# A change to a kernel

A Trainium2 kernel in Tile for eight cores. Each change is traced through the code before it is run; then its result is given, and at the end why.

## The inputs

From the reference program:

~~~python
D_MODEL = 1024
BATCH = 1
SEQ = 512
DEPTH = 2
MIX_WIDTH = D_MODEL
CONV_WIDTH = MIX_WIDTH // 2
CONV_GROUPS = 8
CONV_K = 3
RET_HEADS = 4
RET_WIDTH = MIX_WIDTH - CONV_WIDTH
RET_HEAD_DIM = RET_WIDTH // RET_HEADS
CHUNK = 128
D_FF = 4 * D_MODEL
ROPE_BASE = 10000.0
EPS = 1e-6
N_MOD = 6
IN_SIZES = (CONV_WIDTH, CONV_WIDTH, CONV_WIDTH, RET_WIDTH, RET_WIDTH, RET_WIDTH, RET_WIDTH)
IN_COLS = sum(IN_SIZES)
IN_SPLITS = [int(s) for s in np.cumsum(IN_SIZES)[:-1]]
kernel_name = "hybrid_shortconv_retention_adaln_trunk"
_drawn_inputs = setup_float32
def setup_float32(seed: int = 0) -> dict:
    key = jax.random.key(0)
    ks = jax.random.split(key, 14)
    f32 = jnp.float32
    x = jax.random.normal(ks[0], (BATCH, SEQ, D_MODEL), f32)
    c = jax.random.normal(ks[1], (BATCH, D_MODEL), f32)
    norm1_g = 1.0 + 0.05 * jax.random.normal(ks[2], (DEPTH, D_MODEL), f32)
    w_in = jax.random.normal(ks[3], (DEPTH, D_MODEL, IN_COLS), f32) * D_MODEL ** -0.5
    conv_w = jax.random.normal(ks[4], (DEPTH, CONV_K, CONV_WIDTH), f32) * CONV_K ** -0.5
    ret_norm_g = 1.0 + 0.05 * jax.random.normal(ks[5], (DEPTH, RET_WIDTH), f32)
    w_out = jax.random.normal(ks[6], (DEPTH, MIX_WIDTH, D_MODEL), f32) * MIX_WIDTH ** -0.5
    norm2_g = 1.0 + 0.05 * jax.random.normal(ks[7], (DEPTH, D_MODEL), f32)
    w_up = jax.random.normal(ks[8], (DEPTH, D_MODEL, D_FF), f32) * D_MODEL ** -0.5
    w_down = jax.random.normal(ks[9], (DEPTH, D_FF, D_MODEL), f32) * D_FF ** -0.5
    w_ada = jax.random.normal(ks[10], (DEPTH, D_MODEL, N_MOD * D_MODEL), f32) * (0.5 * D_MODEL ** -0.5)
    b_ada = 0.02 * jax.random.normal(ks[11], (DEPTH, N_MOD * D_MODEL), f32)
    final_g = 1.0 + 0.05 * jax.random.normal(ks[12], (D_MODEL,), f32)
    return {"x": x, "c": c, "norm1_g": norm1_g, "w_in": w_in, "conv_w": conv_w,
            "ret_norm_g": ret_norm_g, "w_out": w_out, "norm2_g": norm2_g,
            "w_up": w_up, "w_down": w_down, "w_ada": w_ada, "b_ada": b_ada,
            "final_g": final_g}
def setup_float32(seed=0):
    import zlib
    import numpy as np
    out = dict(_drawn_inputs(seed))
    spreads = {}
    factors = {'ret_norm_g': 5.365}
    for name, (base, spread) in spreads.items():
        noise = np.random.default_rng([zlib.crc32(name.encode()), seed]).standard_normal(out[name].shape)
        drawn = base * np.exp(spread * noise) if base else spread * noise
        out[name] = __import__('jax').numpy.asarray(drawn.astype(out[name].dtype))
    for name, factor in factors.items():
        out[name] = (out[name] * factor).astype(out[name].dtype)
    return out
def setup_inputs():
    return {k: jnp.asarray(v).astype(jnp.bfloat16) for k, v in setup_float32(0).items()}
~~~

## The kernel

This version passes the check below. Parts that the changes do not touch are left out, as marked.

~~~python
import math
import numpy as np
import concourse.bass as bass
from concourse import mybir
BF = mybir.dt.bfloat16
F32 = mybir.dt.float32
ALU = mybir.AluOpType
ACT = mybir.ActivationFunctionType
P = 128
MM = 0.068
D = 1024
# ... lines 12 to 21 stand in the diff
        "w_out": (None, None, CORES),
        "w_up": (None, None, CORES),
        "w_down": (None, CORES, None),
    }
def _tables():
# ... lines 27 to 36 left out
    const = np.concatenate([np.eye(P), rot, cos, sin], 1).astype(ml_dtypes.bfloat16)
    lg = np.log1p(-np.exp2(-5.0 - np.arange(4)))
    j = np.arange(P)[:, None]
    i = np.arange(P)[None, :]
    dec = np.zeros((4, P, 4, P))
# ... lines 42 to 59 stand in the diff
    def slot(self, tag):
        rec = {"tag": tag, "readers": []}
        return rec
    def add(self, eng, dur, fn, deps, prio, alloc=None, reads=()):
        norm = []
        for d in deps:
            if d is None:
                continue
            t, lat = d if isinstance(d, tuple) else (d, None)
            if lat is None:
                lat = self.SAME[eng] if t.eng == eng else (0.22 if t.eng == "ACT" else 0.14)
            norm.append((t, lat))
        t = Task(len(self.tasks), eng, dur, fn, norm, prio, alloc)
        for rec in reads:
            rec["readers"].append(t)
        self.tasks.append(t)
        return t
    def order(self, nbufs):
# ... lines 78 to 83 stand in the diff
        now = {e: 0.0 for e in todo}
        def ready(t):
            at = 0.0
            for d, lat in t.deps:
                if d.end is None:
                    return None
                at = max(at, d.end + lat)
            if t.alloc is not None:
                u = users[t.alloc["tag"]]
                if len(u) >= nbufs[t.alloc["tag"]]:
                    old = u[-nbufs[t.alloc["tag"]]]
                    for r in old["readers"]:
                        if r.end is None:
                            return None
                        at = max(at, r.end + 0.14)
            return at
        while left:
            best = None
            for e, lst in todo.items():
# ... lines 103 to 108 stand in the diff
                        continue
                    st = max(at, now[e])
                    key = (st, at if e == "DMA" else t.prio, t.idx)
                    if pick is None or key < pick[0]:
                        pick = (key, t, st)
                    if e == "SP":
                        break
                if pick is not None and (best is None or pick[2] < best[2]):
# ... lines 117 to 123 stand in the diff
            if not todo[e]:
                del todo[e]
            left -= 1
        return sorted(self.tasks, key=lambda t: (t.start, t.idx))
def kernel(tc, ins, outs):
# ... lines 129 to 132 left out
    const_d = nc.inline_tensor(const_np, name="tab_const")
    dec_d = nc.inline_tensor(dec_np, name="tab_dec")
    role_d = nc.inline_tensor(role_np, name="tab_role")
    x, w_in = ins["x"], ins["w_in"]
    from contextlib import ExitStack
    es = ExitStack()
    with es:
        res = es.enter_context(tc.sbuf_pool(name="res", bufs=1))
        wk = es.enter_context(tc.sbuf_pool(name="wk", bufs=3))
        pp = es.enter_context(tc.psum_pool(name="pp", bufs=8))
        def R(shape, dt, name, tag=None):
            return res.tile(shape, dt, name=name, tag=tag or name)
        def W(shape, dt, tag):
            return wk.tile(shape, dt, name=tag, tag=tag, bufs=BUFS.get(tag, 2))
        def PS(tag, name):
            return pp.tile([P, 512], F32, name=name, tag=tag, bufs=NBUFS[tag])
        def PSB(tag, name):
            return pp.tile([P, 1024], BF, name=name, tag=tag, bufs=NBUFS[tag])
# ... lines 151 to 154 left out
        pid_v = nc.vector.partition_id()
        ones = R([P, P], BF, "ones")
        nc.vector.memset(ones[:], 1.0)
        onesm = R([P, P], BF, "onesm")
# ... lines 159 to 165 stand in the diff
        bpad = R([P, 4, P], BF, "bpad")
        nc.vector.memset(bpad[:], 0.0)
        pbuf = [R([P, 2 + T], BF, f"pbuf{l}") for l in range(2)]
        for l in range(2):
            nc.vector.memset(pbuf[l][:, 0:2], 0.0)
        const = R([P, 1280], BF, "const")
        ident = const[:, 0:128]
# ... lines 173 to 175 left out
        crow = R([8, P], BF, "crow")
        xo = R([P, NC, P], BF, "xo")
        V2 = R([32, P], BF, "V2")
        role = R([P, 2], F32, "role")
        dec = R([P, 4, P], BF, "dec")
        was = [R([P, 8, P], BF, f"was{m}", tag=f"xw{m}") for m in range(2)]
        win = [[R([P, 8, P], BF, f"win0_{m}") for m in range(4)], [None] * 4]
# ... lines 183 to 185 left out
        wdn = [R([P, 4, D], BF, "wdn0"), None]
        wa2 = R([P, 8, 768], BF, "wa2")
        mb = R([P, 8, 4], F32, "mb")
        mc = R([P, 8, 6], F32, "mc")
        yall = [[R([P, 8, P], BF, f"yall{l}_{c}") for c in range(NC)] for l in range(2)]
        h2all = [[R([P, 8, P], BF, f"h2all{l}_{c}") for c in range(NC)] for l in range(2)]
# ... lines 192 to 198 stand in the diff
        VT = R([P, 16], F32, "VT")
        own = {}
        st = {}
        plan = Plan()
# ... lines 203 to 211 stand in the diff
            return (t, 1.0)
# ... lines 213 to 226 stand in the diff
            for q in range(n):
                L["win", l, m] = load(1.46 / n, dma(lambda q=q: win[l][m][:, q * s_:(q + 1) * s_, :], w_in[l][q * s_ * P:(q + 1) * s_ * P, bass.ds(offs[m], P)].rearrange("(k p) c -> p k c", p=P)), deps)
        load_win(0, 0, 2)
# ... lines 230 to 235 stand in the diff
        load(0.01, dma(lambda: V2[7:13, :], ins["conv_w"][:, :, bass.ds(head * 128, P)].rearrange("l k p -> (l k) p")))
        L["vs"] = load(0.05, dma(lambda: role[:], role_d[bass.ds(pid, 1)].rearrange("o p b -> p (o b)")))
        for hh in range(2):
            L["tab"] = load(0.4, dma(lambda hh=hh: const[:, 256 + 512 * hh:768 + 512 * hh], const_d[:, 256 + 512 * hh:768 + 512 * hh]))
# ... lines 240 to 247 left out
        def load_wup(l):
            for k in range(8):
                L["wup", l] = load(0.4, dma(lambda k=k: wup[l][:, k, :], ins["w_up"][l][k * P:(k + 1) * P, :]))
        def load_wdn(l, deps=()):
            for k in range(4):
                for hh in range(2):
# ... lines 254 to 259 stand in the diff
        def bcast(dst, src, pat, dur, deps, prio, kind="repeat"):
            def fn():
                sem = free_sems.pop(0)
                d = dst()
                inc = own["cc"].remote_dma_broadcast_einops(d, src(), remote_sem=sem, **{kind: pat})
                own["cc"].wait_inc(sem, inc, acquire=[d])
# ... lines 266 to 268 left out
        AG = "R p f -> S p R f"
        PE, DVE, ACTE = "PE", "DVE", "ACT"
        add = plan.add
# ... lines 272 to 278 stand in the diff
            sidx[0] += 1
            d = {}
            def f_sq():
                d["sq"] = W([P, P], BF, "sq")
                act(d["sq"][:], src(), ACT.Square)
            t1 = add(ACTE, 0.2, f_sq, dep, prio)
            rec = plan.slot(tag)
# ... lines 286 to 288 left out
            t2 = add(PE, MM, f_mm, [t1], prio, alloc=rec)
# ... lines 290 to 296 left out
        def ln_ms(key, prio, tag="misc"):
# ... lines 298 to 309 left out
        def expo(d, name, dt, scale, dep, prio):
            def fn():
                d[name] = W([P, P], dt, name)
                act(d[name][:], d["ln"][:], ACT.Exp, scale=scale)
            return add(ACTE, 0.2, fn, [dep], prio)
        def rcol(key, prio, tag="misc"):
# ... lines 316 to 328 left out
        d0 = {}
        rx = plan.slot("misc")
        def f():
            d0["px"] = PSB("misc", "px")
            for c in range(NC):
                nc.tensor.transpose(d0["px"][:, c * P:(c + 1) * P], xo[:, c, :], ident)
        t_px = add(PE, 0.45, f, [L["xo"], L["const0"]], 0, alloc=rx)
        t_xres = add(DVE, 0.6, lambda: vec.tensor_copy(xres[:].rearrange("p c t -> p (c t)"), d0["px"][:, 0:512]), [t_px], 0.5, reads=[rx])
        rc_ = plan.slot("misc")
        def f():
            d0["pc"] = PSB("misc", "pc")
            nc.tensor.transpose(d0["pc"][:, 0:8], crow[:], ident[0:8, 0:8])
# ... lines 341 to 343 left out
        def f():
            act(ce[:], d0["pc"][:, 0:8], ACT.Exp, scale=-1.0)
            act(ce[:], ce[:], ACT.Ln, bias=1.0)
# ... lines 347 to 354 stand in the diff
            for m in (1, 0):
                for k in range(8):
                    mm(d0["pa"][:, m:m + 1], was[m][:, k, :], cact[:, k:k + 1], k == 0, k == 7)
# ... lines 358 to 388 stand in the diff
            rec = plan.slot("misc")
            prev = t_cact
            for m in range(nt):
# ... lines 392 to 399 left out
            def f():
                d["src"] = R([P, nt], F32, "src_" + name)
                vec.tensor_copy(d["src"][:], d["ps"][:, 0:nt])
# ... lines 403 to 419 left out
            def f():
                d["pt"] = PSB("misc", "pbt")
                for m in range(4):
                    nc.tensor.transpose(d["pt"][:, m * P:(m + 1) * P], bpad[:, m, :], ident)
# ... lines 424 to 427 left out
        def pick(full, n, name):
            o = R([P, n], F32, name)
            def f():
                vec.tensor_copy(o[:].rearrange("p (m o) -> p m o", o=1), full[:].rearrange("p r m -> p (r m)").rearrange("p (m j) -> p m j", j=8)[:, :, bass.ds(pid_v, 1)])
# ... lines 432 to 458 stand in the diff
        t_ob = add(DVE, 0.1, fpick, [r_mb], 11)
        t_mb = add(DVE, 0.1, lambda: vec.scalar_tensor_tensor(out=a2_0[:], in0=ob[:, 2:3], scalar=1.0, in1=VT[:, 2:3], op0=ALU.add, op1=ALU.mult), [t_ob, t_vt], 11)
        own["g1", 0], own["g2", 0], own["a2", 0] = ob[:, 0:1], ob[:, 3:4], a2_0[:]
# ... lines 462 to 466 left out
        def load_win1(m):
            first = [True]
            for q in range(4):
# ... lines 470 to 476 stand in the diff
        load_wout(1)
        load_wup(1)
        for k in range(4):
            for hh in range(2):
# ... lines 481 to 487 stand in the diff
        oc, fpick = pick(mc, 6, "own_c")
        ac = R([P, 2], F32, "a_1")
        t_oc = add(DVE, 0.1, fpick, [r_mc], P_C)
        def f():
            vec.scalar_tensor_tensor(out=ac[:, 0:1], in0=oc[:, 1:2], scalar=1.0, in1=VT[:, 1:2], op0=ALU.add, op1=ALU.mult)
            vec.scalar_tensor_tensor(out=ac[:, 1:2], in0=oc[:, 4:5], scalar=1.0, in1=VT[:, 3:4], op0=ALU.add, op1=ALU.mult)
        t_mc = add(DVE, 0.2, f, [t_oc, t_vt], P_C)
# ... lines 495 to 503 stand in the diff
        def IN(l, c):
            p = prio_of(l, c, 0)
            d = {}
            st["in", l, c] = d
            rq, rg = plan.slot("in"), plan.slot("in")
            h = h1[l][c]
            lo = l == 0
            got = rcv["h1", l, c]
# ... lines 512 to 520 left out
            def f():
                d["pvg"] = PS("in", "pvg")
                for k in range(8):
                    mm(d["pvg"][:, 128:256], win[l][3][:, k, :], h[:, k, :], k == 0, lo and k == 7)
            t = add(PE, 8 * MM, f, [got, L["win", l, 3]], p + 0.1, alloc=rg)
# ... lines 526 to 532 stand in the diff
                    act(d["qk"][:].rearrange("p a b -> p (a b)"), d["pqk"][:, 0:256], ACT.Copy)
                d["t_qk"] = add(ACTE, 0.27, f, [tq], p + 0.3, reads=[rq])
                def f():
# ... lines 536 to 545 stand in the diff
                t_rms = expo(dl, "rms", BF, 0.5, tl, p)
                t_r = expo(dl, "r", F32, -0.5, tl, p)
                dc, t_rc = rcol(key, p + 0.2)
                br, t_br = own["bin"]
                def f():
                    for m in range(2):
                        mm(d["pqk"][:, m * P:(m + 1) * P], br[:, m, :], dl["rms"][:], False, m == 1)
                tq = add(PE, 2 * MM, f, [tq, t_rms, t_br], p + 0.15)
                def f():
                    mm(d["pvg"][:, 128:256], br[:, 3, :], dl["rms"][:], False, False)
                    mm(d["pvg"][:, 0:128], dl["rms"][:], br[:, 2, :], False, True)
                tv = add(PE, 2 * MM, f, [tv, t_rms, t_br], p + 0.25)
                def f():
                    d["qk"] = W([P, 2, P], BF, "qk")
                    vec.tensor_tensor(out=d["qk"][:], in0=d["pqk"][:, 0:256].rearrange("p (a b) -> p a b", a=2), in1=dl["r"][:].unsqueeze(1).to_broadcast([P, 2, P]), op=ALU.mult)
                d["t_qk"] = add(DVE, 0.34, f, [tq, t_r], p + 0.3, reads=[rq])
                def f():
# ... lines 563 to 572 stand in the diff
            rp = plan.slot("pr")
            def f():
                d["pr"] = PS("pr", "pr")
                mm(d["pr"][:, 0:256], rotm, d["qk"][:].rearrange("p a b -> p (a b)"), True, True)
            t_rot = add(PE, 2 * MM, f, [d["t_qk"]], p, alloc=rp)
            def f():
                d["t1"] = W([P, 2, P], BF, "t1")
                vec.tensor_tensor(out=d["t1"][:], in0=d["qk"][:], in1=cosT[:, c * P:(c + 1) * P].unsqueeze(1).to_broadcast([P, 2, P]), op=ALU.mult)
            t1 = add(DVE, 0.2, f, [d["t_qk"], L["tab"]], p)
            def f():
                d["t2"] = W([P, 2, P], BF, "t2")
                vec.tensor_tensor(out=d["t2"][:], in0=d["pr"][:, 0:256].rearrange("p (a b) -> p a b", a=2), in1=sinT[:, c * P:(c + 1) * P].unsqueeze(1).to_broadcast([P, 2, P]), op=ALU.mult)
            t2 = add(DVE, 0.34, f, [t_rot, L["tab"]], p, reads=[rp])
            def f():
                kr[l][c] = R([P, 2, P], BF, f"qkr{l}_{c}")
                vec.tensor_tensor(out=kr[l][c][:], in0=d["t1"][:], in1=d["t2"][:], op=ALU.add)
# ... lines 589 to 592 left out
            def f():
                d["psc"] = PS("misc", "psc")
                for j in range(c + 1):
                    mm(d["psc"][:, j * P:(j + 1) * P], kr[l][j][:, 1, :], kr[l][c][:, 0, :], True, True)
            t = add(PE, (c + 1) * MM, f, [done["k", l, j] for j in range(c + 1)], p + 0.3, alloc=rsc)
            def f():
                d["sT"] = W([P, 512], BF, "sT")
                vec.tensor_tensor(out=d["sT"][:, 0:n], in0=d["psc"][:, 0:n], in1=dec[:].rearrange("p b i -> p (b i)")[:, 512 - n:512], op=ALU.mult)
            t = add(DVE, 0.07 + 0.133 * (c + 1), f, [t, L["dec"]], p + 0.3, reads=[rsc])
            def f():
                for j in range(c + 1):
                    mm(d["pr"][:, 256:384], vv[l][j][:], d["sT"][:, j * P:(j + 1) * P], j == 0, j == c)
            t_o = add(PE, (c + 1) * MM, f, [t] + [done["v", l, j] for j in range(c + 1)], p + 0.5)
            def f():
                d["osq"] = W([P, P], BF, "osq")
                act(d["osq"][:], d["pr"][:, 256:384], ACT.Square)
            t = add(ACTE, 0.16, f, [t_o], p + 0.5, reads=[rp])
            t_var = add(PE, MM, lambda: mm(d["pr"][:, 384:512], onesm[:], d["osq"][:], True, True), [t], p + 0.6)
            def f():
                d["rstd"] = W([P, P], F32, "rstd")
                act(d["rstd"][:], d["pr"][:, 384:512], ACT.Ln, bias=epst[:, 0:1])
            t = add(ACTE, 0.25, f, [t_var], p + 0.6, reads=[rp])
            t_rstd = add(ACTE, 0.2, lambda: act(d["rstd"][:], d["rstd"][:], ACT.Exp, scale=-0.5), [t], p + 0.6)
            def f():
                d["e"] = W([P, P], F32, "ge")
                act(d["e"][:], d["g"][:], ACT.Exp, scale=-1.0)
            t = add(ACTE, 0.2, f, [d["t_g"]], p + 0.4)
# ... lines 620 to 642 stand in the diff
            t = add(DVE, 0.2, f, [t_o, t_g1], p + 0.6, reads=[rp])
            t = add(DVE, 0.2, lambda: vec.tensor_tensor(out=d["tmp"][:], in0=d["tmp"][:], in1=d["rstd"][:], op=ALU.mult), [t, t_rstd], p + 0.6)
            def f():
                d["y"] = W([P, P], BF, "y")
                vec.tensor_tensor(out=d["y"][:], in0=d["tmp"][:], in1=d["G2"][:], op=ALU.add)
            t = add(DVE, 0.2, f, [t, t_g2], p + 0.6)
            rcv["y", l, c] = bcast(lambda: yall[l][c][:], lambda: d["y"][:], AG, 0.73, [t], p + 0.6)
        def send_x(l, c, key, scale, dst, t, deps, p):
            d = {}
            def f():
                d["hs"] = W([P, P], BF, "hs")
                vec.tensor_scalar(out=d["hs"][:], in0=xres[:, c, :], scalar1=scale, scalar2=None, op0=ALU.mult)
# ... lines 655 to 658 left out
        def OUT(l, c):
            p = prio_of(l, c, 3)
            d = {}
            rec = plan.slot("misc")
            def f():
                d["po"] = PS("misc", "pout")
                for k in range(8):
                    mm(d["po"][:, 0:P], wout[l][:, k, :], yall[l][c][:, k, :], k == 0, k == 7)
# ... lines 667 to 672 stand in the diff
            d = {}
            st["u", l, c] = d
            rec = plan.slot("ff")
            t = None
            for m in range(4):
                def f(m=m):
                    if m == 0:
                        d["pu"] = PS("ff", "pu")
                    for k in range(8):
                        mm(d["pu"][:, m * P:(m + 1) * P], wup[l][:, k, m * P:(m + 1) * P], h2all[l][c][:, k, :], k == 0 and m == 0, False)
# ... lines 683 to 689 stand in the diff
                for m in range(4):
                    mm(d["pu"][:, m * P:(m + 1) * P], br[:, m, :], dl["rms"][:], False, m == 3)
            t = add(PE, 4 * MM, f, [t, t_rms, t_br], p)
            d["t_u"] = []
            for hh in range(2):
                sl = slice(hh * 256, hh * 256 + 256)
# ... lines 696 to 705 left out
        def DN(l, c):
            p = prio_of(l, c, 7)
            d = st["u", l, c]
            td = []
            for hh in range(2):
                rec = plan.slot("ff")
                t = None
                for q in range(2):
                    def f(hh=hh, q=q):
                        if q == 0:
                            d["pd", hh] = PS("ff", "pd")
                        for m in (2 * q, 2 * q + 1):
                            g = hh * 4 + m
# ... lines 719 to 739 stand in the diff
            t = add(DVE, 0.34, f, [rcv["rs", l, c]], p)
            def f():
                d["s2"] = W([P, 2, P], F32, "s2")
                vec.tensor_tensor(out=d["s2"][:], in0=d["s1"][:, 0:2, :], in1=d["s1"][:, 2:4, :], op=ALU.add)
            t = add(DVE, 0.25, f, [t], p)
            def f():
                d["s3"] = W([P, P], F32, "s3")
                vec.tensor_tensor(out=d["s3"][:], in0=d["s2"][:, 0, :], in1=d["s2"][:, 1, :], op=ALU.add)
            t = add(DVE, 0.2, f, [t], p)
# ... lines 749 to 782 stand in the diff
            with tc.manual_schedule():
                for t in tasks:
                    if t.fn is not None:
                        t.fn()
~~~

## The check

Each version is built for the chip and then run in the instruction-level simulator with its race detector on. The run must end, and the outputs must be finite and agree with the reference within bounds. A version can fail by a data race, a semaphore race, a deadlock, NaN or inf, wrong values, a read of memory that it has not written, or a refusal by the build. The simulator fills memory that was never written with NaN and refuses most reads of bytes that still belong to an earlier tile. Tile gives a tile its slot at its first write; tiles of one tag take their slots in the order in which the code first writes them, while other ready work may be reordered; a deadlock over slots is found when the kernel is built.

## Change 1, to the kernel above

~~~diff
--- before.py
+++ after.py
@@ -12,10 +12,11 @@
 T = 512
 NC = 4
 EPS = 1e-6
-BUFS = {"hs": 4, "y": 3, "r": 3, "sq": 4, "row": 4, "r2": 4, "rms": 3, "ln": 3, "rc": 4, "gt": 3, "qk": 3, "G1": 3, "G2": 3}
+BUFS = {"hs": 4, "y": 3, "r": 2, "sq": 4, "row": 4, "r2": 3, "rms": 3, "ln": 3, "rc": 4, "gt": 3, "qk": 3, "G1": 3, "G2": 3}
 NBUFS = {"in": 2, "pr": 2, "ff": 2, "misc": 2}
 BASE = (10.0, 40.0)
 STEP = 7.0
+MIX = 0.3
 CORES = ("core_a", "core_b", "hbm")
 def input_shard_spec():
     return {
@@ -42,18 +43,19 @@
     for h in range(4):
         for b in range(4):
             diff = 128 * (3 - b) + i - j
-            dec[h, :, b, :] = np.where(diff >= 0, np.exp(lg[h] * np.maximum(diff, 0)), 0.0) * d ** -0.5
+            dec[h, :, b, :] = np.where(diff >= 0, np.exp(lg[h] * np.maximum(diff, 0)), 0.0) * d ** -0.5 / 128.0
     role = np.zeros((8, P, 2), np.float32)
     role[4:, :, 0] = 1.0
     role[:4, :, 1] = 1.0
     return const, dec.astype(ml_dtypes.bfloat16), role
 class Task:
-    __slots__ = ("eng", "dur", "fn", "deps", "prio", "alloc", "start", "end", "idx")
+    __slots__ = ("eng", "dur", "fn", "deps", "prio", "alloc", "at", "start", "end", "idx")
     def __init__(self, idx, eng, dur, fn, deps, prio, alloc):
         self.idx, self.eng, self.dur, self.fn, self.deps, self.prio, self.alloc = idx, eng, dur, fn, deps, prio, alloc
         self.start = self.end = None
+        self.at = prio
 class Plan:
-    SAME = {"PE": 0.0, "DVE": 0.12, "ACT": 0.15, "POOL": 0.05, "SP": 0.0, "DMA": 0.0}
+    SAME = {"PE": 0.0, "DVE": 0.12, "ACT": 0.15, "POOL": 0.05, "SP": 0.0, "DMA": 0.0, "CLOCK": 0.0}
     def __init__(self):
         self.tasks = []
         self.slots = {}
@@ -78,6 +80,15 @@
         free = {}
         users = {tag: [] for tag in nbufs}
         todo = {}
+        succ = {}
+        for t in self.tasks:
+            for dep, lat in t.deps:
+                succ.setdefault(dep, []).append((t, lat))
+        tail = {}
+        for t in reversed(self.tasks):
+            tail[t] = t.dur + max([lat + tail[n] for n, lat in succ.get(t, [])], default=0.0)
+        for t in self.tasks:
+            t.prio = MIX * t.prio - (1.0 - MIX) * tail[t]
         for t in self.tasks:
             todo.setdefault(t.eng, []).append(t)
         left = len(self.tasks)
@@ -103,6 +114,8 @@
                 pick = None
                 for t in lst:
                     at = ready(t)
+                    if e == "CLOCK":
+                        at = t.at
                     if at is None:
                         if e == "SP":
                             break
@@ -117,7 +130,7 @@
                     best = (e, pick[1], pick[2])
             e, t, st = best
             t.start, t.end = st, st + t.dur
-            now[e] = t.end
+            now[e] = t.end if e != "CLOCK" else 0.0
             if t.alloc is not None:
                 users[t.alloc["tag"]].append(t.alloc)
             todo[e].remove(t)
@@ -159,7 +172,7 @@
         nc.vector.memset(onesm[:], 1.0 / 128.0)
         epst = R([P, 1], F32, "epst")
         nc.vector.memset(epst[:], EPS)
-        stat = R([P, 20 * P], BF, "stat")
+        stat = R([P, 16 * P], BF, "stat")
         nc.vector.memset(stat[:], 0.0)
         zrow = R([P, 1280], BF, "zrow")
         nc.gpsimd.memset(zrow[:], 0.0)
@@ -192,7 +205,8 @@
         rs = [[R([P, 8, P], BF, f"rs{l}_{c}") for c in range(NC)] for l in range(2)]
         h1 = [[R([P, 8, P], BF, f"h1_{l}_{c}") for c in range(NC)] for l in range(2)]
         fin = [R([P, 8, P], BF, f"fin{c}") for c in range(NC)]
-        shared = [mb[:], mc[:], stat[:]]
+        ssall = [R([P, 8, 1], F32, f"ssall{c}") for c in range(NC)]
+        shared = [mb[:], mc[:], stat[:]] + [t[:] for t in ssall]
         for group in (*yall, *h2all, *rs, *h1, fin):
             shared += [t[:] for t in group]
         xres = R([P, NC, P], F32, "xres")
@@ -203,9 +217,21 @@
         free_sems = []
         own_cols = bass.ds(pid * 128, P)
         loads = []
+        pace = [0.0, 0.0]
+        last_pe = [None]
+        gate_info = mybir.DependencyInfo(mybir.DependencyClass.Sync, mybir.DependencyReason.DATA)
         def load(dur, fn, deps=()):
             if len(loads) >= 8:
                 deps = (*deps, (loads[-8], 0.9))
+            if pace[1]:
+                pace[0] += pace[1]
+                gate = plan.add("CLOCK", 0.0, None, [], pace[0])
+                deps = (*deps, gate)
+                plain = fn
+                def fn():
+                    inst = plain()
+                    if last_pe[0] is not None:
+                        tc.add_manual_dep(inst.ins, last_pe[0].ins.name, gate_info, reason="paces the weight loads")
             q = plan.add("SP", 0.46, fn, deps, 0)
             t = plan.add("DMA", dur, None, [(q, 0.7)], 0)
             loads.append(t)
@@ -213,14 +239,20 @@
         def dma(dst, src):
             return lambda: nc.sync.dma_start(out=dst(), in_=src)
         L = {}
-        L["const0"] = load(0.18, dma(lambda: const[:, 0:256], const_d[:, 0:256]))
-        L["crow"] = load(0.02, dma(lambda: crow[:], ins["c"][0].rearrange("(k p) -> k p", p=P)))
+        V1 = R([32, P], BF, "V1")
+        wa_v = ins["w_ada"][0].rearrange("(k p) (m c) -> p k m c", p=P, m=6)
+        def load_a(dur, fn):
+            q = plan.add("ACT", 0.06, fn, [], -100)
+            return (plan.add("DMA", dur, None, [(q, 1.2)], 0), 1.0)
+        def dma_a(dst, src):
+            return lambda: nc.scalar.dma_start(out=dst(), in_=src)
         L["xo"] = load(0.73, dma(lambda: xo[:], x[0, :, own_cols].rearrange("(n p) d -> p n d", p=P)))
-        wa_v = ins["w_ada"][0].rearrange("(k p) (m c) -> p k m c", p=P, m=6)
+        L["const0"] = load_a(0.18, dma_a(lambda: const[:, 0:256], const_d[:, 0:256]))
+        L["crow"] = load_a(0.02, dma_a(lambda: crow[:], ins["c"][0].rearrange("(k p) -> k p", p=P)))
         for m in (1, 0):
             L["was", m] = load(1.46, dma(lambda m=m: was[m][:], wa_v[:, :, m, own_cols]))
-        load(0.01, dma(lambda: V2[0:2, :], ins["norm1_g"][:, own_cols]))
-        L["v0"] = load(0.01, dma(lambda: V2[13:15, :], ins["b_ada"][0].rearrange("(m c) -> m c", m=6)[0:2, own_cols]))
+        load(0.01, dma(lambda: V1[0:1, :], ins["norm1_g"][0:1, own_cols]))
+        L["v0"] = load(0.01, dma(lambda: V1[1:3, :], ins["b_ada"][0].rearrange("(m c) -> m c", m=6)[0:2, own_cols]))
         offs = [pid * 128 + 512 + hi * 512, pid * 128 + 1024 + hi * 512, pid * 128 + 2048, pid * 128 + hi * 2560]
         def load_win(l, m, n, deps=()):
             s_ = 8 // n
@@ -230,6 +262,7 @@
         load_win(0, 1, 2)
         load_win(0, 3, 2)
         load_win(0, 2, 2)
+        load(0.01, dma(lambda: V2[0:2, :], ins["norm1_g"][:, own_cols]))
         load(0.01, dma(lambda: V2[2:4, :], ins["norm2_g"][:, own_cols]))
         load(0.01, dma(lambda: V2[4:5, :], ins["final_g"][own_cols].rearrange("(o p) -> o p", o=1)))
         load(0.01, dma(lambda: V2[5:7, :], ins["ret_norm_g"][:, bass.ds(head * 128, P)]))
@@ -254,6 +287,7 @@
                     L["wdn", l] = load(0.4, dma(lambda k=k, hh=hh: wdn[l][:, k, 512 * hh:512 * hh + 512], ins["w_down"][l][k * P:(k + 1) * P, 512 * hh:512 * hh + 512]), deps)
         load_wout(0)
         load_wup(0)
+        pace[0], pace[1] = 20.0, 0.75
         load_wdn(0)
         for k in range(8):
             L["wa2"] = load(0.6, dma(lambda k=k: wa2[:, k, :], ins["w_ada"][1][k * P:(k + 1) * P, bass.ds(pid * 768, 768)]))
@@ -272,7 +306,7 @@
         act = nc.scalar.activation
         vec = nc.vector
         def mm(o, lhsT, rhs, start, stop):
-            nc.tensor.matmul(o, lhsT, rhs, start=start, stop=stop)
+            last_pe[0] = nc.tensor.matmul(o, lhsT, rhs, start=start, stop=stop)
         sidx = [0]
         def stats(key, src, dep, prio, tag="misc"):
             i = sidx[0]
@@ -347,8 +381,31 @@
             act(ce[:], ce[:], ACT.Exp, scale=-1.0)
         t_ce = add(ACTE, 0.6, f, [t_pc], 0, reads=[rc_])
         t_cact = add(DVE, 0.1, lambda: vec.tensor_tensor(out=cact[:], in0=d0["pc"][:, 0:8], in1=ce[:], op=ALU.mult), [t_ce], 0, reads=[rc_])
-        for c in range(NC):
-            stats(("s1", 0, c), lambda c=c: xres[:, c, :], [t_xres], c + 1, tag="ff")
+        def f():
+            d0["sq"] = R([P, 512], BF, "sq0")
+            act(d0["sq"][:], d0["px"][:, 0:512], ACT.Square)
+        t = add(ACTE, 0.48, f, [t_px], 0.1, reads=[rx])
+        rs0 = plan.slot("ff")
+        def f():
+            d0["ps0"] = PS("ff", "ps0")
+            mm(d0["ps0"][:], ones[:], d0["sq"][:], True, True)
+        t = add(PE, 0.43, f, [t], 0.1, alloc=rs0)
+        def f():
+            d0["row"] = R([1, 512], BF, "row0")
+            act(d0["row"][:], d0["ps0"][0:1, :], ACT.Copy)
+        t = add(ACTE, 0.48, f, [t], 0.1, reads=[rs0])
+        got0 = bcast(lambda: stat[0:8, 0:512], lambda: d0["row"][:], "R p f -> S (R p) f", 0.02, [t], 0.1)
+        sidx[0] = 4
+        rs1 = plan.slot("ff")
+        def f():
+            d0["ps1"] = PS("ff", "ps1")
+            mm(d0["ps1"][:], ones[:], stat[:, 0:512], True, True)
+        t = add(PE, 0.43, f, [got0], 0.1, alloc=rs1)
+        def f():
+            d0["ln"] = R([P, 512], F32, "ln0")
+            act(d0["ln"][:], d0["ps1"][:], ACT.Ln, bias=epst[:, 0:1], scale=1.0 / D)
+        t = add(ACTE, 0.48, f, [t], 0.1, reads=[rs1])
+        t_r0 = add(ACTE, 0.5, lambda: act(d0["ln"][:], d0["ln"][:], ACT.Exp, scale=-0.5), [t], 0.1)
         ra = plan.slot("misc")
         def f():
             d0["pa"] = PS("misc", "pa")
@@ -358,31 +415,36 @@
         t_pa = add(PE, 0.45, f, [t_cact, L["was", 0], L["was", 1]], 0.2, alloc=ra)
         rv = plan.slot("in")
         def f():
-            d0["pv"] = PSB("in", "pv")
-            nc.tensor.transpose(d0["pv"][:, 0:15], V2[0:15, :], ident[0:15, 0:15])
-        t_pv = add(PE, 0.1, f, [L["vs"], L["v0"]], 0.1, alloc=rv)
+            d0["pv1"] = PSB("in", "pv1")
+            nc.tensor.transpose(d0["pv1"][:, 0:3], V1[0:3, :], ident[0:3, 0:3])
+        t_pv = add(PE, 0.1, f, [L["v0"], L["const0"]], 0.1, alloc=rv)
         vs = R([P, 4], F32, "vs")
         a1 = R([P, 1], F32, "a1_0")
         def f():
-            vec.tensor_copy(vs[:, 0:2], d0["pv"][:, 13:15])
+            vec.tensor_copy(vs[:, 0:2], d0["pv1"][:, 1:3])
             vec.tensor_tensor(out=vs[:, 2:4], in0=d0["pa"][:, 0:2], in1=vs[:, 0:2], op=ALU.add)
-            vec.scalar_tensor_tensor(out=a1[:], in0=vs[:, 3:4], scalar=1.0, in1=d0["pv"][:, 0:1], op0=ALU.add, op1=ALU.mult)
+            vec.scalar_tensor_tensor(out=a1[:], in0=vs[:, 3:4], scalar=1.0, in1=d0["pv1"][:, 0:1], op0=ALU.add, op1=ALU.mult)
         t_a1 = add(DVE, 0.4, f, [t_pa, t_pv], 0.1, reads=[ra, rv])
+        rv2 = plan.slot("misc")
+        def f():
+            d0["pv"] = PSB("misc", "pv")
+            nc.tensor.transpose(d0["pv"][:, 0:13], V2[0:13, :], ident[0:13, 0:13])
+        t_pv2 = add(PE, 0.1, f, [L["vs"], t_pa], 3, alloc=rv2)
         def f():
             pv = d0["pv"]
             vec.tensor_copy(VT[:, 0:5], pv[:, 0:5])
             vec.tensor_scalar(out=VT[:, 5:7], in0=pv[:, 5:7], scalar1=role[:, 0:1], scalar2=None, op0=ALU.mult)
             vec.tensor_scalar(out=VT[:, 7:13], in0=pv[:, 7:13], scalar1=role[:, 1:2], scalar2=None, op0=ALU.mult)
-        t_vt = add(DVE, 0.35, f, [t_pv, L["vs"]], 2, reads=[rv])
+        t_vt = add(DVE, 0.35, f, [t_pv2, L["vs"]], 3, reads=[rv2])
         rcv = {}
         for c in range(NC):
-            d, t = ln_ms(("s1", 0, c), c + 2, tag="ff")
-            t = expo(d, "r", F32, -0.5, t, c + 2)
+            d = {}
             def f(c=c, d=d):
-                vec.scalar_tensor_tensor(out=d["r"][:], in0=xres[:, c, :], scalar=a1[:], in1=d["r"][:], op0=ALU.mult, op1=ALU.mult)
+                rr = d0["ln"][:, c * P:(c + 1) * P]
+                vec.scalar_tensor_tensor(out=rr, in0=xres[:, c, :], scalar=a1[:], in1=rr, op0=ALU.mult, op1=ALU.mult)
                 d["hs"] = W([P, P], BF, "hs")
-                vec.tensor_scalar(out=d["hs"][:], in0=d["r"][:], scalar1=vs[:, 2:3], scalar2=None, op0=ALU.add)
-            t = add(DVE, 0.55, f, [t, t_a1], c + 2)
+                vec.tensor_scalar(out=d["hs"][:], in0=rr, scalar1=vs[:, 2:3], scalar2=None, op0=ALU.add)
+            t = add(DVE, 0.55, f, [t_r0, t_a1, t_xres], c + 2)
             rcv["h1", 0, c] = bcast(lambda c=c: h1[0][c][:], lambda d=d: d["hs"][:], AG, 0.73, [t], c + 2)
         def gemv(dst, wt, nt, boff, name, wdep, prio):
             d = {}
@@ -432,27 +494,8 @@
             return o, f
         def up_tiles(l):
             return [wup[l][:, :, m * P:(m + 1) * P] for m in range(4)]
-        def center_v(l, deps, prio):
-            s_ = R([P, 8], F32, f"wvs{l}")
-            wc = R([P, 8, P], BF, f"wvc{l}")
-            d = {}
-            def f1():
-                vec.tensor_reduce(out=s_[:], in_=win[l][2][:], axis=mybir.AxisListType.X, op=ALU.add)
-            t = add(DVE, 1.2, f1, deps, prio)
-            def f2():
-                vec.tensor_scalar(out=s_[:], in0=s_[:], scalar1=1.0 / P, scalar2=None, op0=ALU.mult)
-            t = add(DVE, 0.07, f2, [t], prio)
-            for hh in range(2):
-                def f3(hh=hh):
-                    sl = slice(4 * hh, 4 * hh + 4)
-                    vec.tensor_tensor(out=wc[:, sl, :], in0=win[l][2][:, sl, :], in1=s_[:, sl].unsqueeze(2).to_broadcast([P, 4, P]), op=ALU.subtract)
-                    if hh == 1:
-                        win[l][2] = wc
-                t = add(DVE, 0.6, f3, [t], prio)
-            return t
         def prio_of(l, c, off):
             return BASE[l] + STEP * c + off
-        t_wc = [center_v(0, [L["win", 0, 2]], 3), None]
         r_mb, t_gb = gemv(lambda: mb[:], wa1, 4, 0, "mb", L["wa1"], 11)
         ob, fpick = pick(mb, 4, "own_b")
         a2_0 = R([P, 1], F32, "a2_0")
@@ -470,7 +513,7 @@
                 def f(q=q):
                     if q == 0:
                         alloc_win1(m)
-                    nc.sync.dma_start(out=win[1][m][:, 2 * q:2 * q + 2, :], in_=w_in[1][2 * q * P:(2 * q + 2) * P, bass.ds(offs[m], P)].rearrange("(k p) c -> p k c", p=P))
+                    return nc.sync.dma_start(out=win[1][m][:, 2 * q:2 * q + 2, :], in_=w_in[1][2 * q * P:(2 * q + 2) * P, bass.ds(offs[m], P)].rearrange("(k p) c -> p k c", p=P))
                 L["win", 1, m] = load(0.37, f, [t_pa])
         for m in (2, 0, 1, 3):
             load_win1(m)
@@ -481,7 +524,7 @@
                 def f(k=k, hh=hh):
                     if k == 0 and hh == 0:
                         alloc_wdn1()
-                    nc.sync.dma_start(out=wdn[1][:, k, 512 * hh:512 * hh + 512], in_=ins["w_down"][1][k * P:(k + 1) * P, 512 * hh:512 * hh + 512])
+                    return nc.sync.dma_start(out=wdn[1][:, k, 512 * hh:512 * hh + 512], in_=ins["w_down"][1][k * P:(k + 1) * P, 512 * hh:512 * hh + 512])
                 L["wdn", 1] = load(0.4, f, [t_gb])
         P_C = 22
         r_mc, t_gc = gemv(lambda: mc[:], wa2, 6, 512, "mc", L["wa2"], P_C)
@@ -495,9 +538,20 @@
         own["g1", 1], own["g2", 1] = oc[:, 2:3], oc[:, 5:6]
         own["a1", 1], own["a2", 1] = ac[:, 0:1], ac[:, 1:2]
         t_mod = [t_mb, t_mc]
-        t_wc[1] = center_v(1, [L["win", 1, 2]], P_C + 2)
-        own["bin"] = bias_row(lambda: win[1], lambda: mc[:].rearrange("p r m -> p (r m)")[:, 0:8], "in1", [r_mc, t_wc[1], L["win", 1, 0], L["win", 1, 1], L["win", 1, 3]], P_C + 3)
+        own["bin"] = bias_row(lambda: win[1], lambda: mc[:].rearrange("p r m -> p (r m)")[:, 0:8], "in1", [r_mc, L["win", 1, 2], L["win", 1, 0], L["win", 1, 1], L["win", 1, 3]], P_C + 3)
         own["bup", 1] = bias_row(lambda: up_tiles(1), lambda: mc[:].rearrange("p r m -> p (r m)")[:, 24:32], "up1", [r_mc, L["wup", 1]], P_C + 12)
+        rowt = R([P, 2, P], F32, "rowt")
+        dg = R([P, 2, P], BF, "dg")
+        def f():
+            vec.tensor_scalar(out=dg[:, 0, :], in0=ident, scalar1=own["g2", 1], scalar2=None, op0=ALU.mult)
+            vec.tensor_scalar(out=dg[:, 1, :], in0=ident, scalar1=VT[:, 4:5], scalar2=None, op0=ALU.mult)
+        t = add(DVE, 0.3, f, [t_mc, t_vt], P_C + 20)
+        rr_ = plan.slot("misc")
+        def f():
+            d0["prow"] = PS("misc", "prow")
+            mm(d0["prow"][:, 0:256], ones[:], dg[:].rearrange("p a b -> p (a b)"), True, True)
+        t = add(PE, 0.14, f, [t], P_C + 20, alloc=rr_)
+        own["rowt"] = add(ACTE, 0.27, lambda: act(rowt[:].rearrange("p a b -> p (a b)"), d0["prow"][:, 0:256], ACT.Copy), [t], P_C + 20, reads=[rr_])
         kr = [[None] * NC for _ in range(2)]
         vv = [[None] * NC for _ in range(2)]
         done = {}
@@ -526,7 +580,7 @@
             def f():
                 for k in range(8):
                     mm(d["pvg"][:, 0:128], h[:, k, :], win[l][2][:, k, :], k == 0 and lo, lo and k == 7)
-            tv = add(PE, 8 * MM, f, [got, t, t_wc[l]], p + 0.2)
+            tv = add(PE, 8 * MM, f, [got, t, L["win", l, 2]], p + 0.2)
             if lo:
                 def f():
                     d["qk"] = W([P, 2, P], BF, "qk")
@@ -536,10 +590,6 @@
                     d["g"] = W([P, P], BF, "gt")
                     act(d["g"][:], d["pvg"][:, 128:256], ACT.Copy)
                 d["t_g"] = add(ACTE, 0.16, f, [t], p + 0.5, reads=[rg])
-                def f():
-                    vv[l][c] = R([P, P], BF, f"v{l}_{c}")
-                    vec.tensor_copy(vv[l][c][:], d["pvg"][:, 0:128])
-                done["v", l, c] = add(DVE, 0.2, f, [tv], p + 1, reads=[rg])
             else:
                 key = ("s1", 1, c)
                 dl, tl = ln_ms(key, p)
@@ -563,10 +613,16 @@
                     d["g"] = W([P, P], BF, "gt")
                     vec.tensor_tensor(out=d["g"][:], in0=d["pvg"][:, 128:256], in1=dl["r"][:], op=ALU.mult)
                 d["t_g"] = add(DVE, 0.2, f, [tv, t_r], p + 0.5, reads=[rg])
-                def f():
-                    vv[l][c] = R([P, P], BF, f"v{l}_{c}")
-                    act(vv[l][c][:], d["pvg"][:, 0:128], ACT.Copy, scale=dc["rc"][:, 0:1])
-                done["v", l, c] = add(ACTE, 0.16, f, [tv, t_rc], p + 1, reads=[rg])
+            def f():
+                d["vr"] = W([P, P], BF, "vr")
+                d["vm"] = W([P, 1], F32, "vm")
+                sc = 1.0 if lo else dc["rc"][:, 0:1]
+                act(d["vr"][:], d["pvg"][:, 0:128], ACT.Copy, scale=sc, accum_out=d["vm"][:])
+            t = add(ACTE, 0.25, f, [tv, None if lo else t_rc], p + 1, reads=[rg])
+            def f():
+                vv[l][c] = R([P, P], BF, f"v{l}_{c}")
+                vec.tensor_scalar(out=vv[l][c][:], in0=d["vr"][:], scalar1=128.0, scalar2=d["vm"][:, 0:1], op0=ALU.mult, op1=ALU.subtract)
+            done["v", l, c] = add(DVE, 0.13, f, [t], p + 1)
         def RA(l, c):
             p = prio_of(l, c, 1)
             d = st["in", l, c]
@@ -620,23 +676,24 @@
             t = add(ACTE, 0.2, lambda: act(d["e"][:], d["e"][:], ACT.Ln, bias=1.0), [t], p + 0.4)
             t = add(ACTE, 0.2, lambda: act(d["e"][:], d["e"][:], ACT.Exp, scale=-1.0), [t], p + 0.4)
             def f():
-                d["G1"] = W([P, P], F32, "G1")
+                d["G1"] = W([P, P], BF, "G1")
                 vec.scalar_tensor_tensor(out=d["G1"][:], in0=d["g"][:], scalar=VT[:, 5 + l:6 + l], in1=d["e"][:], op0=ALU.mult, op1=ALU.mult)
             t_g1 = add(DVE, 0.26, f, [t, t_vt], p + 0.4)
             pb = pbuf[l]
             w0 = 7 + 3 * l
-            t = add(DVE, 0.135, lambda: vec.tensor_tensor(out=pb[:, 2 + c * P:2 + (c + 1) * P], in0=d["qk"][:, 0, :], in1=d["qk"][:, 1, :], op=ALU.mult), [d["t_qk"]], p + 0.45)
+            pool = nc.gpsimd
+            t = add("POOL", 0.4, lambda: pool.tensor_tensor(out=pb[:, 2 + c * P:2 + (c + 1) * P], in0=d["qk"][:, 0, :], in1=d["qk"][:, 1, :], op=ALU.mult), [d["t_qk"]], p + 0.45)
             done["pb", l, c] = t
             def f():
-                d["cv"] = W([P, P], F32, "cv")
+                d["cv"] = W([P, P], BF, "cv")
                 vec.tensor_scalar(out=d["cv"][:], in0=pb[:, c * P:c * P + P], scalar1=VT[:, w0:w0 + 1], scalar2=None, op0=ALU.mult)
-            t = add(DVE, 0.2, f, [t, t_vt, done.get(("pb", l, c - 1))], p + 0.45)
+            t = add(DVE, 0.13, f, [t, t_vt, done.get(("pb", l, c - 1))], p + 0.45)
             for kk in (1, 2):
-                t = add(DVE, 0.26, lambda kk=kk: vec.scalar_tensor_tensor(out=d["cv"][:], in0=pb[:, c * P + kk:c * P + kk + P], scalar=VT[:, w0 + kk:w0 + kk + 1], in1=d["cv"][:], op0=ALU.mult, op1=ALU.add), [t], p + 0.45)
-            def f():
-                d["G2"] = W([P, P], F32, "G2")
-                vec.tensor_tensor(out=d["G2"][:], in0=d["g"][:], in1=d["cv"][:], op=ALU.mult)
-            t_g2 = add(DVE, 0.2, f, [t, d["t_g"]], p + 0.45)
+                t = add(DVE, 0.2, lambda kk=kk: vec.scalar_tensor_tensor(out=d["cv"][:], in0=pb[:, c * P + kk:c * P + kk + P], scalar=VT[:, w0 + kk:w0 + kk + 1], in1=d["cv"][:], op0=ALU.mult, op1=ALU.add), [t], p + 0.45)
+            def f():
+                d["G2"] = W([P, P], BF, "G2")
+                pool.tensor_tensor(out=d["G2"][:], in0=d["g"][:], in1=d["cv"][:], op=ALU.mult)
+            t_g2 = add("POOL", 0.4, f, [t, d["t_g"]], p + 0.45)
             def f():
                 d["tmp"] = W([P, P], F32, "otmp")
                 vec.tensor_tensor(out=d["tmp"][:], in0=d["pr"][:, 256:384], in1=d["G1"][:], op=ALU.mult)
@@ -667,6 +724,20 @@
             t = add(PE, 8 * MM, f, [rcv["y", l, c], L["wout", l]], p, alloc=rec)
             t = add(DVE, 0.26, lambda: vec.scalar_tensor_tensor(out=xres[:, c, :], in0=d["po"][:, 0:P], scalar=own["g1", l], in1=xres[:, c, :], op0=ALU.mult, op1=ALU.add), [t, t_mod[l], done.get(("x", c))], p, reads=[rec])
             done["x", c] = t
+            if l == 1:
+                def f():
+                    d["xb"] = W([P, P], BF, "xb")
+                    act(d["xb"][:], xres[:, c, :], ACT.Copy)
+                t2 = add(ACTE, 0.2, f, [t], p + 8)
+                rx2 = plan.slot("misc")
+                def f():
+                    d["px"] = PSB("misc", "pxt")
+                    nc.tensor.transpose(d["px"][:, 0:P], d["xb"][:], ident)
+                t2 = add(PE, MM, f, [t2], p + 8, alloc=rx2)
+                def f():
+                    st["xt", c] = R([P, P], F32, f"xt{c}")
+                    act(st["xt", c][:], d["px"][:, 0:P], ACT.Copy)
+                done["xt", c] = add(ACTE, 0.16, f, [t2], p + 8, reads=[rx2])
             rcv["h2", l, c], _ = send_x(l, c, "s2", own["a2", l], lambda: h2all[l][c][:], t, [], p)
         def UP(l, c):
             p = prio_of(l, c, 5)
@@ -683,7 +754,20 @@
                 t = add(PE, 8 * MM, f, [t, rcv["h2", l, c], L["wup", l]], p, alloc=rec if m == 0 else None)
             dl, tl = ln_ms(("s2", l, c), p)
             t_rms = expo(dl, "rms", BF, 0.5, tl, p)
-            d["t_r2"] = expo(dl, "r2", F32, -1.0, tl, p + 3)
+            if l == 0:
+                d["t_r2"] = expo(dl, "r2", F32, -1.0, tl, p + 3)
+            else:
+                i2, r_, _ = st["stat", ("s2", l, c)]
+                rcc = plan.slot("misc")
+                def f():
+                    d["pc2"] = PS("misc", "pcol")
+                    mm(d["pc2"][:, 0:1], stat[:, i2 * P:(i2 + 1) * P], ones[:, 0:1], True, True)
+                t_ = add(PE, 0.05, f, [r_], p + 3, alloc=rcc)
+                def f():
+                    d["r2c"] = W([P, 1], F32, "r2c")
+                    act(d["r2c"][:], d["pc2"][:, 0:1], ACT.Ln, bias=epst[:, 0:1], scale=1.0 / D)
+                    act(d["r2c"][:], d["r2c"][:], ACT.Exp, scale=-1.0)
+                d["t_r2"] = add(ACTE, 0.5, f, [t_], p + 3, reads=[rcc])
             d["dl"] = dl
             br, t_br = own["bup", l]
             def f():
@@ -719,21 +803,22 @@
                             for k in range(4):
                                 mm(d["pd", hh][:, m * P:(m + 1) * P], wdn[l][:, k, g * P:(g + 1) * P], d["u2"][:, k * P:(k + 1) * P], k == 0, k == 3)
                     t = add(PE, 8 * MM, f, [t, *d["t_u"], L["wdn", l]], p, alloc=rec if q == 0 else None)
-                def f(hh=hh):
-                    if hh == 0:
+                if hh == 0:
+                    def f():
                         d["part"] = W([P, 8, P], BF, "part")
-                    dst = d["part"][:, hh * 4:hh * 4 + 4, :].rearrange("p a b -> p (a b)")
-                    if hh == 0:
-                        vec.tensor_copy(dst, d["pd", hh][:])
-                    else:
-                        act(dst, d["pd", hh][:], ACT.Copy)
-                td.append(add(DVE if hh == 0 else ACTE, 0.6 if hh == 0 else 0.48, f, [t], p, reads=[rec]))
+                        act(d["part"][:, 0:4, :].rearrange("p a b -> p (a b)"), d["pd", 0][:], ACT.Copy)
+                    td.append(add(ACTE, 0.48, f, [t], p, reads=[rec]))
+                else:
+                    td.append(add(DVE, 0.33, lambda: vec.tensor_copy(d["part"][:, 4:6, :].rearrange("p a b -> p (a b)"), d["pd", 1][:, 0:256]), [t], p, reads=[rec]))
+                    td.append(add(ACTE, 0.27, lambda: act(d["part"][:, 6:8, :].rearrange("p a b -> p (a b)"), d["pd", 1][:, 256:512], ACT.Copy), [t], p, reads=[rec]))
             rcv["rs", l, c] = bcast(lambda: rs[l][c][:], lambda: d["part"][:], "R P S F -> S P R F", 0.73, td, p, kind="rearrange")
         def RS(l, c):
             p = prio_of(l, c, 9)
             d = st["u", l, c]
             r = rs[l][c]
             dl = d["dl"]
+            if l == 1:
+                return LAST(c, d, r, p)
             def f():
                 d["s1"] = W([P, 4, P], BF, "s1")
                 vec.tensor_tensor(out=d["s1"][:], in0=r[:, 0:4, :], in1=r[:, 4:8, :], op=ALU.add)
@@ -749,34 +834,48 @@
             t = add(DVE, 0.26, lambda: vec.scalar_tensor_tensor(out=d["s3"][:], in0=d["s3"][:], scalar=own["g2", l], in1=dl["r2"][:], op0=ALU.mult, op1=ALU.mult), [t, d["t_r2"], t_mod[l]], p)
             t = add(DVE, 0.2, lambda: vec.tensor_tensor(out=xres[:, c, :], in0=d["s3"][:], in1=xres[:, c, :], op=ALU.add), [t], p)
             done["x", c] = t
-            if l == 0:
-                rcv["h1", 1, c], _ = send_x(1, c, "s1", own["a1", 1], lambda: h1[1][c][:], t, [t_mod[1]], p)
-                return
-            def f():
-                d["hs"] = W([P, P], BF, "hs")
-                vec.tensor_scalar(out=d["hs"][:], in0=xres[:, c, :], scalar1=VT[:, 4:5], scalar2=None, op0=ALU.mult)
-            t2 = add(DVE, 0.2, f, [t], p)
+            rcv["h1", 1, c], _ = send_x(1, c, "s1", own["a1", 1], lambda: h1[1][c][:], t, [t_mod[1]], p)
+        def LAST(c, d, r, p):
             rec = plan.slot("misc")
             def f():
-                d["pf"] = PSB("misc", "pf")
-                nc.tensor.transpose(d["pf"][:, 0:P], d["hs"][:], ident)
-            t2 = add(PE, MM, f, [t2], p, alloc=rec)
-            def f():
-                d["ft"] = W([P, P], BF, "ft")
-                vec.tensor_copy(d["ft"][:], d["pf"][:, 0:P])
-            t2 = add(DVE, 0.2, f, [t2], p, reads=[rec])
-            got = bcast(lambda: fin[c][:], lambda: d["ft"][:], AG, 0.73, [t2], p)
-            stats(("fin", 2, c), lambda: xres[:, c, :], [t], p)
-            dc, t3 = rcol(("fin", 2, c), p)
+                d["pz"] = PS("misc", "pz")
+                for k in range(8):
+                    mm(d["pz"][:, 0:P], r[:, k, :], ident, k == 0, k == 7)
+            t = add(PE, 8 * MM, f, [rcv["rs", 1, c]], p, alloc=rec)
+            def f():
+                d["z"] = W([P, P], F32, "z")
+                vec.scalar_tensor_tensor(out=d["z"][:], in0=d["pz"][:, 0:P], scalar=d["r2c"][:, 0:1], in1=rowt[:, 0, :], op0=ALU.mult, op1=ALU.mult)
+            t = add(DVE, 0.26, f, [t, d["t_r2"], own["rowt"]], p, reads=[rec])
+            t = add(DVE, 0.2, lambda: vec.tensor_tensor(out=d["z"][:], in0=d["z"][:], in1=st["xt", c][:], op=ALU.add), [t, done["xt", c]], p)
+            def f():
+                d["zs"] = W([P, P], BF, "zs")
+                d["ss"] = W([P, 1], F32, "ss")
+                act(d["zs"][:], d["z"][:], ACT.Square, accum_out=d["ss"][:])
+            ts = add(ACTE, 0.3, f, [t], p)
+            def f():
+                d["xg"] = W([P, P], BF, "xg")
+                vec.tensor_tensor(out=d["xg"][:], in0=d["z"][:], in1=rowt[:, 1, :], op=ALU.mult)
+            tg = add(DVE, 0.2, f, [t, own["rowt"]], p)
+            got = bcast(lambda: fin[c][:], lambda: d["xg"][:], AG, 0.73, [tg], p)
+            gots = bcast(lambda: ssall[c][:], lambda: d["ss"][:], AG, 0.02, [ts], p)
+            def f():
+                d["rc"] = W([P, 1], F32, "rcf")
+                vec.tensor_reduce(out=d["rc"][:], in_=ssall[c][:].rearrange("p r o -> p (r o)"), axis=mybir.AxisListType.X, op=ALU.add)
+            t = add(DVE, 0.08, f, [gots], p)
+            def f():
+                act(d["rc"][:], d["rc"][:], ACT.Ln, bias=epst[:, 0:1], scale=1.0 / D)
+                act(d["rc"][:], d["rc"][:], ACT.Exp, scale=-0.5)
+            t = add(ACTE, 0.4, f, [t], p)
             ot = fin[c][:].rearrange("p r f -> p (r f)")
-            t4 = add(DVE, 0.6, lambda: vec.tensor_scalar(out=ot, in0=ot, scalar1=dc["rc"][:, 0:1], scalar2=None, op0=ALU.mult), [got, t3], p)
-            add("SP", 0.46, lambda: nc.sync.dma_start(out=out[0, c * P:(c + 1) * P, :], in_=ot), [t4], p)
+            t1 = add(DVE, 0.35, lambda: vec.tensor_scalar(out=ot[:, 0:640], in0=ot[:, 0:640], scalar1=d["rc"][:, 0:1], scalar2=None, op0=ALU.mult), [got, t], p)
+            t2 = add(ACTE, 0.4, lambda: act(ot[:, 640:1024], ot[:, 640:1024], ACT.Copy, scale=d["rc"][:, 0:1]), [got, t], p)
+            add("SP", 0.46, lambda: nc.sync.dma_start(out=out[0, c * P:(c + 1) * P, :], in_=ot), [t1, t2], p)
         for l in range(2):
             for stage in (IN, RA, OUT, UP, DN, RS):
                 for c in range(NC):
                     stage(l, c)
         tasks = plan.order(NBUFS)
-        nsem = 2 + 9 * NC + 5 * NC
+        nsem = 2 + 9 * NC + 1 + 4 * NC
         with tc.collective(replica_groups=G, shared_outs=shared, sems=nsem) as cc:
             own["cc"] = cc
             free_sems.extend(cc.sems)
~~~

### Trace

1. Hunks in order.
   - BUFS: "r" goes 3→2 and "r2" 4→3. MIX is added.
   - `dec` gets `/ 128.0`.
   - Task gets `at`; Plan gets an engine "CLOCK"; `order` rewrites each `prio` from `tail`.
   - `stat` shrinks from 20 to 16 blocks. `ssall` (4 tiles [P,8,1] F32) joins `shared`.
   - `load` gets pacing gates and a manual dependency on `last_pe[0]`.
   - `const0` and `crow` move to the ACT queue. V1 holds three early rows, and V2 loses rows 13:15.
   - First statistics become one 512-wide pass with one broadcast into `stat[0:8, 0:512]`.
   - `pv1` uses tag "in", `pv` uses tag "misc". `center_v` is removed.
   - `rowt`/`dg` are added. V is centred per token (`vr`, `vm`).
   - G1, cv and G2 become BF, with two products on Pool.
   - OUT of layer 1 adds `xb`/`xt`; UP of layer 1 adds `r2c`; DN's copies are split; LAST replaces the layer-1 tail. `nsem` changes.

2. Semaphores. Does `free_sems.pop(0)` run dry? Data broadcasts are h1 8, y 8, h2 8, rs 8 and fin 4, which is 36 = 9*NC. Statistics are now 1 combined, plus s2 of layer 0 (4), s1 of layer 1 (4), s2 of layer 1 (4) and ss (4), which is 1 + 16. The two gemv exchanges make 2. The total is 55, and `2 + 9 * NC + 1 + 4 * NC` = 55. Each broadcast has its own semaphore, so no increment of another one meets its wait.

3. `stat` indices. After the combined pass `sidx[0] = 4`. Twelve `stats` calls take blocks 4 to 15, and the last ends at column 16*128 = 2048, the new width. The combined pass fills rows 0..7 of columns 0..511. The other rows are zero from `memset(stat[:], 0.0)`, so `ones` against `stat[:, 0:512]` sums eight shards. `ps0` and `ps1` are 512 fp32, one bank each.

4. Early vectors. V1 row 0 is norm1_g of layer 0; rows 1:3 are b_ada parts 0 and 1. The transpose takes `V1[0:3, :]`, all written. `vs[:, 0:2]` comes from `pv1[:, 1:3]` and `a1` from `pv1[:, 0:1]`, matching. V2 rows 0:2, 2:4, 4:5, 5:7 and 7:13 cover 13 rows, and the transpose reads `V2[0:13, :]`. `L["vs"]` is loaded after them on SP, so those writes come before the read in the written order. Odd transpose widths 3 and 13 start at a bank's beginning; the Trainium skill's PSUM page says only the half-word after an odd 2-byte count is zeroed, and nothing reads it. Each DVE instruction here has at most one PSUM tensor.

5. Plan. `reversed(self.tasks)` visits successors before predecessors because dependencies exist before the task does. CLOCK tasks have no dependencies and start at `t.at`, kept from the original prio, so rewriting `prio` does not move them. An SP load whose gate has not ended gives None and blocks only SP; CLOCK then supplies a candidate. In `load`, `plain = fn` is local to each call, so the wrapper does not recurse. The two multi-line loaders now `return nc.sync.dma_start(...)`, so `inst.ins` exists. The manual edge goes from a DMA to an earlier emitted matmul, which cannot depend on that later DMA. No cycle arises.

6. Does the V centring agree? `vr` holds V·scale, and `accum_out` gives `vm` = its sum over 128 columns. `vv` = 128·vr − vm = 128·(v − mean). `dec` carries 1/128, so the mix is unchanged. The layer-1 bias is added into pvg before the copy, so it is centred too. `lo` uses scale 1.0. All deps on `t_wc` become `L["win", l, 2]`, and `win[l][2]` is no longer swapped. Closed.

7. Pool operands. `pb` is written from `qk`, and `G2` from `g` and `cv`, all SBUF; Pool cannot reach PSUM, and none is in PSUM here. The next reader of `pb` is DVE, with task dependency `t` and `done["pb", l, c-1]`; the tile accesses give the waits. Tap kk=2 reads up to column c*128+130, just the written end. Columns 0:2 are memset.

8. `rowt`. `dg` = ident scaled by per-partition g2 and final_g; `ones` against `dg` gives out[i,j] = g[j] on every partition. `oc` is written before `t_mc`, and `VT[:, 4:5]` is in the dependencies. LAST: `r[:, k, :]` as stationary against `ident` sums eight shards transposed into [token, d]. `xt` is the transposed residual after OUT, and nothing in layer 1 rewrites `xres` later. `r2c` is per token, from stat columns against `ones[:, 0:1]`. So z = r2·g2·sum + x. `ss` is gathered into `ssall[c]` [P,8,1], reduced, and turned into rsqrt(mean + EPS). The old form multiplied x by final_g and the same factor. Values agree to bf16 rounding.

9. The output. DVE scales `ot[:, 0:640]`, ACT scales 640:1024, disjoint, and the store depends on `[t1, t2]`. `part`: ACT writes blocks 0..3, DVE 4..5, ACT 6..7, all in `td` before the broadcast. Is `part` created first? hh=0 creates it, and hh=1's copies come after at least 8 further matmuls (about 0.54 in the plan). Each half of hh=0 also has a longer tail than the same half of hh=1, so it is favoured on PE. Its copy would have to wait over half a microsecond on ACT; the printed lines do not show that.

10. Slots. "r" is now used only by layer-1 IN, and "r2" only by layer 0. `r2c` gets the default 2 slots for four chunks. Could `r2c` of chunk 2 sit on ACT before the `part` copy of chunk 0 that its release needs? That would be a cycle. `r2c` has prio p+3 = 62 for chunk 2, against 47 for DN(1,0), and the `part` copy has the longer tail. Layer-1 chunks arrive staggered by the layer-0 chain. About two chunks of PE work, each near 9 in plan time, lie between, while chunk 0 needs about 12 from h2 to z. The margin is moderate and the exact order follows from the plan; it stays the open risk. `vr`, `z`, `xg` and `rcf` have short lives. In RS of layer 0, "r2" with 3 slots has a wider margin.

11. Space. Added: sq0 1 KiB, row0 1, ln0 2, rowt 1, dg 0.5, xt 2, V1 and `ssall` about 0.4 and about 3 in work tiles. Removed: wvc 4, stat 1, "r"/"r2" 1, halves of G1, G2 and cv 2, ft 0.5. Net growth is small; the full total cannot be formed.

12. Weighing. Values, semaphore count, first writes and engine legality all close. The riskiest new access is the per-token `r2c` in two slots, which the chunk staggering and the tail-weighted order appear to cover. A pass is forecast, with a slot deadlock as the main alternative.

Verdict before the run: it passes the check (chance of passing: 69 in 100).

### Result

The version deadlocked.

~~~text
concourse.bass_interp.DeadlockException: Deadlock detected!
Tile xb_2031 (needed by I-2032, InstActivation from kernel.py::730) is waiting for a slot of tag 'xb' (without tag= or offset=, a tile's tag is its name) of pool 'wk' (bufs=2); all of that tag's slots are held by xb_1834, xb_1934.
If the tiles on a line above must be live at the same time, raise bufs= for their tag or give some of them another tag.
Core 0, ins I-2049, InstActivation from kernel.py::341 deadlocked waiting for instruction I-2032, InstActivation from kernel.py::730 to start in instruction I-2049
Core 0, ins I-2051, InstActivation from kernel.py::347 deadlocked waiting for instruction I-2049, InstActivation from kernel.py::341 to complete in instruction I-2051
Core 0, ins I-2070, InstMatmult from kernel.py::309 deadlocked waiting for instruction I-2051, InstActivation from kernel.py::347 to complete in instruction I-2070
Core 0, ins I-2071, InstMatmult from kernel.py::309 deadlocked waiting for instruction I-2051, InstActivation from kernel.py::347 to complete in instruction I-2071
Core 0, ins I-2071, InstMatmult from kernel.py::309 deadlocked waiting for instruction I-2070, InstMatmult from kernel.py::309 to start in instruction I-2071
Core 0, ins I-2072, InstMatmult from kernel.py::309 deadlocked waiting for instruction I-2071, InstMatmult from kernel.py::309 to start in instruction I-2072
Core 0, ins I-2073, InstMatmult from kernel.py::309 deadlocked waiting for instruction I-
~~~

## Trying a fix

`I-2032` (line 730, the `xb` copy) is the third write of tag `xb`: `W` gives it `BUFS.get(tag, 2)`, and `xb_1834` and `xb_1934` hold both slots. Each leaves only after its transpose into `d["px"]`, a PE task at `p + 8`. The plan counts PSUM slots but no `wk` slots, so it may put the third copy before the first transpose. ACT stops: `I-2049` (341) awaits `I-2032`, `I-2051` (347) awaits that, and PE matmuls `I-2070` to `I-2072` (309) queue behind; the first transpose is likely behind them. The message is cut at `I-`. The change's `xb` lines set it off. A repair needs one slot per chunk, which leaves the order alone. `r2c` waits likewise across engines; `vm`, `ss`, `rcf`, `vr` and `cv` have similar crossings.

~~~diff
--- before.py
+++ after.py
@@ -13,5 +13,5 @@
 NC = 4
 EPS = 1e-6
-BUFS = {"hs": 4, "y": 3, "r": 2, "sq": 4, "row": 4, "r2": 3, "rms": 3, "ln": 3, "rc": 4, "gt": 3, "qk": 3, "G1": 3, "G2": 3}
+BUFS = {"hs": 4, "y": 3, "r": 2, "sq": 4, "row": 4, "r2": 3, "rms": 3, "ln": 3, "rc": 4, "gt": 3, "qk": 3, "G1": 3, "G2": 3, "xb": 4, "r2c": 4, "vm": 4, "ss": 4, "rcf": 4, "vr": 3, "cv": 3}
 NBUFS = {"in": 2, "pr": 2, "ff": 2, "misc": 2}
 BASE = (10.0, 40.0)
~~~

Four chunks write `xb` once each, so with four slots no copy waits for a transpose; the same holds for `r2c`. `order` never reads `BUFS`, so the planned order stays. The added space is about 1.3 KiB per partition, less than the halved `G1`, `G2` and `cv` gave back. The main risk is a second slot wait that this one hid, in tags such as `r`, `r2` or `z`, under the new tail-weighted order. Chance of passing: 72 in 100.

The patched version was refused by the build.

~~~text
ValueError: Not enough space for pool "wk" with 37.875 kb per partition, max_allocated=0 in MemoryType.SB. There was 37.0625 kb per partition left
Pool allocated at kernel.py:154
~~~

### A second try, on top of the first

The run shows that the first patch fell short on space; whether its slots cure the deadlock is not yet shown, because the build stopped earlier. Pool `wk` asks for 37.875 KiB per partition and 37.0625 are left, so 0.8125 are missing. The first try had added 1.25: `xb` 0.5, `vr` and `cv` 0.25 each, four `[P, 1]` tags 0.0625 each. Before it `wk` took 36.625, a slack of 0.4375, so even `xb` alone did not fit. A repair must free 0.8125 KiB. The change's `sq0` and `row0` take 1 KiB each in `res` under separate tags, yet never need to coexist: `row0` is a copy of `ps0`, whose matmul is the last reader of `sq0`. One tag for both returns 1 KiB and adds no new order.

~~~diff
--- before.py
+++ after.py
@@ -392,5 +392,5 @@
         t = add(PE, 0.43, f, [t], 0.1, alloc=rs0)
         def f():
-            d0["row"] = R([1, 512], BF, "row0")
+            d0["row"] = R([1, 512], BF, "row0", tag="sq0")
             act(d0["row"][:], d0["ps0"][0:1, :], ACT.Copy)
         t = add(ACTE, 0.48, f, [t], 0.1, reads=[rs0])
~~~

With 1 KiB returned, 38.0625 KiB are left for the 37.875 that `wk` asks, a margin of 0.1875. The write of `row0` waits for the `ps0` matmul, which it already had to await through its data, so the shared slot cannot close a cycle. The slots for `xb` and `r2c` stay. What remains is a further slot wait in a default tag such as `z`, or a fault late in layer 1 that the deadlock hid. Chance of passing: 74 in 100.

The patched version passed the check.

The run confirms that the patched version builds within its space and runs without the deadlock; it was not run on a chip. The patch cures the fault: each of the four `xb` copies has a slot. It gives up only SBUF, partly repaid by sharing `sq0`'s slot with `row0`. Nothing shows that the extra slots of `r2c`, `vm`, `ss`, `rcf`, `vr` or `cv` are needed; `z` keeps two. The first try's "A repair needs one slot per chunk" says more than the runs show: four `xb` slots are enough, but three, or another planned order, were not tried.

## Why change 1 failed

The rule is that a tile's first write waits until the tile holding its slot has had its last use; that is the stated slot rule. Where that use stands in another engine's queue, the planner has to place it before anything that waits for the write. `ready` does this only for the tags of `NBUFS`. Before the change nothing here wrote an `xb` tile: the layer-1 residual was not transposed after `OUT`, so these lines had no such wait.

On a chip. The build stops while the instructions are being ordered, so no program exists and nothing reaches a chip.

The trace in hindsight. Step 10 asked the right question of the wrong tile. It tested `r2c`, then closed others with "`vr`, `z`, `xg` and `rcf` have short lives". `xb` appears in step 1 as "OUT of layer 1 adds `xb`/`xt`" and nowhere again. Its default two slots were never set against the four chunks, although its copy and transpose sit at `p + 8`, base priorities 51, 58, 65 and 72.

Step 10 also compared base priorities 62 and 47 and the tails, the two terms of `MIX * t.prio - (1.0 - MIX) * tail[t]`, but left out that `order` sorts by start first. Whether `r2c` would have deadlocked in two slots, the patched version does not show: it gives it four. Step 12 named `r2c` as the riskiest new access, where the run stopped at `xb`, but its main alternative, a slot deadlock, was the right kind.

Step 11 left the full total open. It mattered for the repair: the changed version had 0.4375 KiB per partition to spare, and two more `xb` slots take 0.5.

To carry over. When a change adds a work tile written on one engine and read on another, compare its `bufs` with the number of tiles written under its tag, and check whether the planner models that tag's slots at all. Where there are fewer slots than tiles and it does not, check that the last use of the tile that holds the slot is not queued behind something that waits for the new write. Before raising `bufs`, count the space that is left.
